# A change to a kernel

A Trainium2 kernel in raw Bass. Each change is traced through the code before it is run; then its result is given, and at the end why.

## The inputs

From the reference program:

~~~python
D_MODEL = 1024
BATCH = 1
SEQ = 256
DEPTH = 1
N_MEM = 256
NORM_EPS = 1e-6
NEG_INF = -1e30
MIX_WIDTH = D_MODEL
MOBA_WIDTH = MIX_WIDTH // 2
RET_WIDTH = MIX_WIDTH - MOBA_WIDTH
MOBA_HEAD_DIM = 64
MOBA_HEADS = MOBA_WIDTH // MOBA_HEAD_DIM
MOBA_BLOCK = 256
MOBA_TOPK = 3
MOBA_Q_BLOCK = 32
ROPE_THETA = 500000.0
ROPE_DIM = MOBA_HEAD_DIM // 4
RET_HEADS = 4
RET_V_DIM = RET_WIDTH // RET_HEADS
RET_QK_DIM = RET_V_DIM // 2
RET_CHUNK = 128
RET_THETA = 10000.0
CROSS_HEADS = 4
CROSS_HEAD_DIM = D_MODEL // CROSS_HEADS
D_FF = -(-8 * D_MODEL // (3 * 256)) * 256
W_MQ = MOBA_WIDTH
W_MK = MOBA_WIDTH
W_MV = MOBA_WIDTH
W_RQ = RET_HEADS * RET_QK_DIM
W_RK = RET_HEADS * RET_QK_DIM
W_RV = RET_WIDTH
W_RG = RET_WIDTH
IN_PROJ_WIDTH = W_MQ + W_MK + W_MV + W_RQ + W_RK + W_RV + W_RG
DEPTH_2 = 2
Q_BLOCK = 128
D_FF_2 = 4 * D_MODEL
N_EVEN = (DEPTH_2 + 1) // 2
N_ODD = DEPTH_2 // 2
A_HEADS = 8
A_HEAD_DIM = 64
A_WIDTH = A_HEADS * A_HEAD_DIM
A_ROT_DIM = A_HEAD_DIM // 4
def setup_inputs(seed=0):
    out = dict(first_inputs(seed))
    for name, value in second_inputs(seed + 1).items():
        if name != "x":
            out[name + "_2"] = value
    return out
def setup_inputs(seed=0):
    import zlib
    import numpy as np
    out = dict(_drawn_inputs(seed))
    spreads = {}
    factors = {'norm_mix_pre_2': 2.751,
     'norm_mix_post_2': 4.777,
     'norm_ffn_pre_2': 4.437,
     'norm_ffn_post_2': 4.962,
     'odd_q_norm_2': 8.0,
     'odd_kv_norm_2': 6.608}
    for name, (base, spread) in spreads.items():
        noise = np.random.default_rng([zlib.crc32(name.encode()), seed]).standard_normal(out[name].shape)
        drawn = base * np.exp(spread * noise) if base else spread * noise
        out[name] = __import__('jax').numpy.asarray(drawn.astype(out[name].dtype))
    for name, factor in factors.items():
        out[name] = (out[name] * factor).astype(out[name].dtype)
    return out
~~~

## The kernel

This version passes the check below. Parts that the changes do not touch are left out, as marked.

~~~python
from contextlib import ExitStack
import concourse.bass as bass
import numpy as np
from concourse import mybir
F32 = mybir.dt.float32
F32R = mybir.dt.float32r
I32 = mybir.dt.int32
ALU = mybir.AluOpType
ACT = mybir.ActivationFunctionType
AX = mybir.AxisListType.X
P = 128
SEQ, D = 256, 1024
TT = SEQ // P
KC = D // P
# ... lines 15 to 28 left out
TURNED = len(PRE)
# ... lines 30 to 65 left out
LATENTS = 4 + 4 * 5
# ... lines 67 to 73 left out
def block_kernel(nc, A, out):
    with ExitStack() as ctx:
        def sb(name, shape, dt=F32):
            return ctx.enter_context(nc.sbuf_tensor(name, shape, dt))
        def sem(name):
            return ctx.enter_context(nc.semaphore(name))
# ... lines 80 to 85 left out
        hT_hi, hT_lo = hT[:, :, 0, :], hT[:, :, 1, :]
# ... lines 87 to 105 left out
        PS = ctx.enter_context(nc.psum_tensor("PS", [P, 8, 512], F32))
# ... lines 107 to 109 left out
        flat = work[:].rearrange("p a b -> p (a b)")
# ... lines 111 to 119 left out
        def acc(t, width=None):
# ... lines 121 to 136 left out
        acc_copied = sem("acc_copied")
        tb_ready = sem("tb_ready")
        tb_high = sem("tb_high")
        tb_free = [sem(f"tb_free{i}") for i in range(4)]
# ... lines 141 to 149 left out
        class Steps:
            def __init__(self, eng, s):
                self.eng, self.s, self.n = eng, s, 0
            def mark(self, ins):
                self.n += 1
                ins.then_inc(self.s, 1)
            def wait(self):
                self.eng.wait_ge(self.s, self.n)
            def link(self, ins):
                self.mark(ins)
                self.wait()
        def out_banks(a, t):
            return PS[:, a.out_bank + t, :] if a.H * a.dv == 512 else acc(t).rearrange("p a b -> p (a b)")
        class Attention:
            def __init__(self, name, heads, dv, scale, causal_blocks, q, k, v):
                self.H, self.dv, self.scale, self.q, self.k, self.v = heads, dv, scale, q, k, v
                self.masked = causal_blocks
                self.out_bank, self.score_bank, self.prob_bank = 0, 4, 6
                self.cols = [(0, P), (P, 3 * P)] if causal_blocks else [(0, 2 * P), (2 * P, 4 * P)]
                self.mask = [causal[:, P:2 * P], causal[:]]
                width = self.cols[1][1]
                scored = 3 * width if causal_blocks else 0
                def slots(at, count):
                    return [flat[:, at + i * width:at + (i + 1) * width] for i in range(count)]
                self.paired = causal_blocks and heads == 8
                if self.paired:
                    self.E, self.ET = slots(0, 4), slots(4 * width, 4)
                else:
                    self.S, self.E, self.ET = slots(0, 3), slots(scored, 3), slots(scored + 3 * width, 2)
# ... lines 179 to 189 stand in the diff
            return lambda head, a, b: [tile[:, head, a:b]]
        zeros = gT_hi[:, 0:2, :].rearrange("p c m -> p (c m)")
        tok1 = region(0, TT, 3072)
        qT1, kT1 = region(6144, 4, SEQ), region(7168, 4, SEQ)
        rkT = tok1[:, 0, 0:1024].rearrange("p (h m) -> p h m", m=SEQ)
        rqT = tok1[:, 1, 0:512].rearrange("p (c m) -> p c m", m=SEQ)
        decay = region(9216, 4, 2 * P)
        sil = tok1[:, :, 2560:3072]
        mem = h[:]
        mix = tok1[:, :, 1536:2560]
        k_tok, q_tok, v_tok = h[:], region(2048, TT, D), region(4096, TT, D)
        kT2, qT2 = region(6144, KC, SEQ), region(8192, KC, SEQ)
        moba = Attention("moba", 8, 64, 64**-0.5, True, half_rows(qT1), half_rows(kT1),
# ... lines 203 to 219 left out
        dsa = Attention("dsa", 8, 64, 64**-0.5, True, half_rows(qT3), half_rows(kT3),
                        lambda head, s: vg_tok[:, s, 64 * head:64 * head + 64])
        dsa.out_bank = 2
        dsa.mask = [keep[:, 0:P], keep[:, P:3 * P]]
# ... lines 224 to 230 left out
        dsa.score_bank, dsa.prob_bank = 6, 4
        ret_scores, ret_decayed, ret_out = sem("ret_scores"), sem("ret_decayed"), sem("ret_out")
# ... lines 233 to 244 left out
        def index_head(b, j):
            t, heads = (0, 4) if b < 4 else (1, 2)
            return 2 * (heads * ((b - 4 * t) // 2) + j) + b % 2
        class Mlp:
            def __init__(self, name, chunks, cols, up_name, down_name, gated, rows, after):
                self.rows, self.after = rows, after
                self.summed = sem(name + "_summed")
# ... lines 252 to 257 left out
                self.part = sem(name + "_part")
                self.hid = sem(name + "_hid")
                self.turned = sem(name + "_turned")
                self.high = sem(name + "_high")
# ... lines 262 to 264 left out
            def rows_of(self, tile, c, t):
                at = self.blocks if c == self.n - 1 else 0
# ... lines 267 to 276 left out
        def pair_rows_of(m, tile, c, p):
            at = (m.blocks if c == m.n - 1 else 0) + 2 * p
# ... lines 279 to 281 left out
        ALL, LOW, HIGH = slice(0, P), slice(0, 64), slice(64, P)
# ... lines 283 to 286 left out
        def padded_heads(tile, first=0):
            count = tile.shape[1]
            blocks = slice(first, first + count // 2)
# ... lines 290 to 300 left out
        def by_head(cols):
            heads = cols.rearrange("p (h s d) -> p h s d", s=2, d=64)
# ... lines 303 to 310 left out
        def tb_done(eng, n):
            eng.wait_ge(tb_free[n % 4], n // 4 + 1)
# ... lines 313 to 482 left out
        def _(act):
# ... lines 484 to 511 left out
            def high_banks(count, dst, bank=None):
                for i in range(count):
                    act.wait_ge(tb_ready, n["tb"] + 1)
                    d, blocks = dst(i)
                    act.activation(d, PS[:, 4 + n["tb"] % 4 if bank is None else bank, 0:blocks * P].rearrange("p (b m) -> p b m", m=P),
                                   ACT.Copy).then_inc(tb_high, 1)
                    n["tb"] += 1
# ... lines 519 to 528 left out
            def plain_banks(count, dst, parity=0):
                for i in range(count):
                    if parity is None or i % 2 == parity:
                        act.wait_ge(tb_ready, n["tb"] + 1)
                        for place, rows, blocks in dst(i):
                            ins = act.activation(place, bank_part(n["tb"], rows, blocks), ACT.Copy)
# ... lines 535 to 542 left out
            def evict(t, dsts, stat):
                wait_acc(t)
                scale = by_rows(stat(t))
                for dst, src in dsts(t):
                    ins = act.activation(dst, src, ACT.Copy, scale=scale)
                ins.then_inc(acc_copied, 1)
# ... lines 549 to 585 left out
            def half_rows(tile, chunk):
                return lambda i: (tile[:, chunk:chunk + 4, token_cols(i)], 4)
# ... lines 588 to 632 left out
            def attention(a, heads=None, splits=True):
                for hd in heads or range(a.H):
# ... lines 635 to 638 left out
                    if hd >= 3:
                        act.wait_ge(a.turned, hd - 2)
                    for t in range(TT):
                        if a.masked:
                            act.wait_ge(a.maxed, TT * hd + t + 1)
                        c0, c1 = a.cols[t]
                        src = a.S[hd % 3][:, c0:c1] if a.masked else PS[:, a.score_bank + hd % 2, c0:c1]
                        ins = act.activation(a.E[hd % 3][:, c0:c1], src, ACT.Exp, bias=a.nb[:, hd, t:t + 1],
                                             scale=-1.0 if a.masked else a.scale, accum_out=a.sums[:, hd, t:t + 1])
                    ins.then_inc(a.probs, 1)
            def exponentials(a, pair):
                for hd in (2 * pair, 2 * pair + 1):
                    for t in range(TT):
                        act.wait_ge(a.maxed, TT * hd + t + 1)
                        place = a.E[hd % 4][:, slice(*a.cols[t])]
                        ins = act.activation(place, place, ACT.Exp, bias=a.nb[:, hd, t:t + 1], scale=-1.0, accum_out=a.sums[:, hd, t:t + 1])
                    ins.then_inc(a.probs, 1)
# ... lines 656 to 664 stand in the diff
                return whole(lambda t: tile[:, t, :].rearrange("p (a b) -> p a b", b=512))
            def mlp(m):
                def part(c, it=None, tiles=range(TT)):
                    for t in tiles:
                        if t == 0:
                            act.wait_ge(m.up_done, c + 1 if it is None else it + (c + 1))
                        else:
# ... lines 672 to 674 left out
                        act.activation(part_tile[:, t, 0:256], m.up_bank[t][:, 0:256], ACT.Silu, scale=scale).then_inc(m.part, 1)
                def high(c, it=None):
                    for t in range(TT):
                        k = 2 * c + t + 1
                        act.wait_ge(m.turned, k if it is None else it * 2 + k)
                        act.activation(m.rows_of(gT_hi, c, t),
                                       m.turn_bank[t][:, 0:m.cols].rearrange("p (b m) -> p b m", m=P), ACT.Copy).then_inc(m.high, 1)
# ... lines 682 to 704 left out
            def squared_mlp(m):
                def first_part(t):
# ... lines 707 to 710 left out
                    act.activation(part_tile[:, t, :], m.up_bank[t], ACT.Relu).then_inc(m.part, 1)
                def first_high():
                    for t in range(TT):
                        act.wait_ge(m.turned, t + 1)
                        act.activation(m.rows_of(gT_hi, 0, t), m.turn_bank[t].rearrange("p (b m) -> p b m", m=P), ACT.Copy).then_inc(m.high, 1)
                def high(c, it=None):
                    for p in range(2):
# ... lines 718 to 721 left out
                        act.activation(pair_rows_of(m, gT_hi, c, p), hidT[:, 2 * p:2 * p + 2, :], ACT.Copy).then_inc(m.high, 1)
                def part(c, it=None):
                    for p in range(2):
# ... lines 725 to 729 left out
                        act.activation(sumT[:, 2 * p:2 * p + 2, :], pair_half(p, 1), ACT.Copy).then_inc(m.part, 1)
# ... lines 731 to 763 left out
            at = 0
# ... lines 765 to 792 left out
            values = rows2(tok1[:, :, 2048:3072])
# ... lines 794 to 807 left out
            exponentials(moba, 0)
            split_to(n["used"] + 1)
            for pair in range(2):
                exponentials(moba, pair + 1)
                copy_odd(moba, pair)
            split_to(n["used"] + 2)
            evict(0, rows2(k_tok), mem_rows)
            exponentials(moba, 3)
# ... lines 816 to 823 stand in the diff
            plain_banks(2, tiles2(kT2))
            high_banks(2, half_rows(hT_hi, 4))
            plain_banks(2, lambda i: tiles2(kT2)(2 + i))
            act.wait_ge(ret_ss, TT)
            boundary(0, 4, False)
            group(4, rows2(q_tok), lambda t: rows_stat(0, t))
# ... lines 830 to 851 left out
            act.activation(idx_raw, PS[0:80, 4 + n["tb"] % 4, 0:SEQ], ACT.Copy).then_inc(tb_free[n["tb"] % 4], 1)
            n["tb"] += 1
            act.wait_ge(tb_ready, n["tb"] + 1)
            for t in range(TT):
                scale = by_rows(even_rows(t))
                raw = PS[:, 4 + n["tb"] % 4, P * t:P * t + 80]
                for i in range(2):
                    act.activation(ki_tok[:, t, 64 * i:64 * i + 64], raw[:, 0:64], ACT.Copy, scale=scale).then_inc(idx_copied, 1)
                act.activation(wi[:, t, :], raw[:, 64:80], ACT.Copy, scale=scale).then_inc(idx_copied, 1)
            act.sem_inc(tb_free[n["tb"] % 4], 1)
# ... lines 862 to 866 left out
            def index_relu(first, last):
                for b in range(first, last):
                    act.wait_ge(tb_ready, n["tb"] + 1)
                    act.activation(INDEX_HOME[b], PS[:, 4 + n["tb"] % 4, :], ACT.Relu).then_inc(tb_free[n["tb"] % 4], 1)
# ... lines 871 to 894 left out
            exponentials(dsa, 0)
            split_to(n["used"] + 1)
            for pair in range(2):
                exponentials(dsa, pair + 1)
                copy_odd(dsa, pair)
            evict(0, rows2(vg_tok), even_rows)
            exponentials(dsa, 3)
            evict(1, rows2(vg_tok), even_rows)
            copy_odd(dsa, 2)
            for t in range(TT):
# ... lines 905 to 912 stand in the diff
            split_to(n["used"] + 3)
            n["used"] += 4
            e = n["used"]
            n["copied"] += TT
            def square_latents(t):
                wait_acc(t)
# ... lines 919 to 921 left out
            def high_queries(t):
                high_banks(1, lambda i: (hT_hi[:, 0:3, token_cols(t)], 3))
            def high_keys(t):
                high_banks(1, lambda i: (hT_hi[:, 3:5, token_cols(t)], 2))
# ... lines 926 to 937 left out
            def copy_keys(g):
                act.wait_ge(keys_done, 2 * g + 1)
                for place, bank in key_places(g, 0):
                    ins = act.activation(place, bank, ACT.Copy)
                ins.then_inc(keys_copied, 1)
            def copy_values(g):
                act.wait_ge(values_done, g + 1)
                act.activation(v4[:, 0, 512 * g:512 * g + 512], PS[:, 2, :], ACT.Copy).then_inc(values_copied[0], 1)
# ... lines 946 to 953 left out
            act.dma_start(kT4[64:96, 1:16, :], kT4[64:96, 0:1, :].to_broadcast([32, 15, SEQ])).then_inc(rope_spread, 16)
# ... lines 955 to 984 left out
        def _(dve):
            steps = Steps(dve, dve_step)
            n = {"split": 0, "tb": 0, "high": 0, "copied": 0, "used": 0}
            def split(u, it=None, some=range(KC)):
# ... lines 989 to 992 left out
                for part, cols in enumerate(pieces(u)):
# ... lines 994 to 1000 left out
                    if col is None:
                        ins = dve.tensor_tensor(lo, raw, hi, ALU.subtract)
                    elif FIRST["ukv"] <= u < FIRST["odd_out"]:
                        for low, source, high in zip(by_part(lo), by_head(raw), by_part(hi)):
                            ins = dve.scalar_tensor_tensor(out=low, in0=source, scalar=gcol[:, col + TURNED * k:col + TURNED * k + 1],
                                                           in1=high, op0=ALU.mult, op1=ALU.subtract)
                    else:
                        ins = dve.scalar_tensor_tensor(out=lo, in0=raw, scalar=gcol[:, col + TURNED * k:col + TURNED * k + 1], in1=hi,
                                                       op0=ALU.mult, op1=ALU.subtract)
                if len(pieces(u)) - 1 in some:
                    ins.then_inc(w_low, 1)
# ... lines 1012 to 1019 left out
            def low_banks(count, dst, bank=None):
                for i in range(count):
                    n["high"] += 1
                    dve.wait_ge(tb_high, n["high"])
                    hi, lo, blocks = dst(i)
                    dve.tensor_tensor(lo, PS[:, 4 + n["tb"] % 4 if bank is None else bank, 0:blocks * P].rearrange("p (b m) -> p b m", m=P),
                                      hi.bitcast(F32), ALU.subtract).then_inc(tb_free[n["tb"] % 4], 1)
                    n["tb"] += 1
            def low_half(hi, lo, t, half, bank=None):
                part = (slice(0, P), slice(4 * half, 4 * half + 4), token_cols(t))
# ... lines 1030 to 1034 left out
            def plain_banks(count, dst, parity=1):
                for i in range(count):
                    if i % 2 == parity:
                        dve.wait_ge(tb_ready, n["tb"] + 1)
                        for place, rows, blocks in dst(i):
                            ins = dve.tensor_copy(place, bank_part(n["tb"], rows, blocks))
# ... lines 1041 to 1052 left out
            def rotate(rows, at, half, cos, sin, place=0):
                heads = rows.shape[2]
# ... lines 1055 to 1061 left out
                steps.wait()
# ... lines 1063 to 1088 left out
            def add_to_stream(b, t):
                stat = added(b, t)
                steps.wait()
                dve.wait_ge(rstd_ready, stat + 1)
                for i in range(2):
                    cols = slice(512 * i, 512 * i + 512)
                    dve.scalar_tensor_tensor(out=x[:, t, cols], in0=work[:, 2 * t + i, :], scalar=rstd[:, stat:stat + 1], in1=x[:, t, cols],
                                             op0=ALU.mult, op1=ALU.add).then_inc(x_ready, 1)
# ... lines 1097 to 1137 left out
            def attention(a, heads=None, splits=True, rows=None):
                def masked_max(hd):
                    dve.wait_ge(a.scores, hd + 1)
                    if hd >= 3:
                        dve.wait_ge(a.probs, hd - 2)
                    if a.masked:
                        for t in range(TT):
                            c0, c1 = a.cols[t]
# ... lines 1146 to 1148 left out
                    else:
                        steps.link(dve.tensor_reduce(a.mx[:, hd, :], PS[:, a.score_bank + hd % 2, :].rearrange("p (t s) -> p t s", t=TT),
                                                     AX, ALU.max))
                        dve.tensor_scalar(a.nb[:, hd, :], a.mx[:, hd, :], -a.scale, None, ALU.mult).then_inc(a.maxed, 1)
                def copy_turned(hd):
                    dve.wait_ge(a.turned, hd + 1)
                    if hd >= 2:
                        dve.wait_ge(a.summed, hd - 1)
                    dve.tensor_copy(a.ET[hd % 2], PS[:, a.prob_bank + hd % 2, 0:a.cols[1][1]]).then_inc(a.copied, 1)
# ... lines 1158 to 1166 left out
            def masked_maxima(a, pair):
                for hd in (2 * pair, 2 * pair + 1):
                    dve.wait_ge(a.scores, hd + 1)
                    if hd >= 4:
                        dve.wait_ge(a.turned, hd - 3)
                    for t in range(TT):
                        c0, c1 = a.cols[t]
# ... lines 1174 to 1184 stand in the diff
                if t == 0:
                    dve.wait_ge(a.summed, heads.stop)
                    steps.link(dve.reciprocal(a.sums[:, heads, :], a.sums[:, heads, :]))
                dve.tensor_tensor(dst[:, t, 512 * half:512 * half + 512].rearrange("p (h d) -> p h d", d=a.dv),
                                  PS[:, 2 * t + half, :].rearrange("p (h d) -> p h d", d=a.dv),
                                  a.sums[:, heads, t:t + 1].to_broadcast([P, a.H // 2, a.dv]), ALU.mult).then_inc(h_ready, 1)
            def out_rows(a, meanwhile=None, first=True):
                if first:
                    for t in range(TT):
                        low_half(hT_hi, hT_lo, t, 0)
                for t in range(TT):
                    normalise_half(a, h, t, 1)
                if meanwhile:
# ... lines 1198 to 1200 left out
            def normalise(a, dst):
                dve.wait_ge(a.summed, a.H)
                steps.link(dve.reciprocal(a.sums, a.sums))
                for t in range(TT):
                    dve.tensor_tensor(dst[:, t, 0:a.H * a.dv].rearrange("p (h d) -> p h d", d=a.dv),
                                      out_banks(a, t).rearrange("p (h d) -> p h d", d=a.dv),
                                      a.sums[:, :, t:t + 1].to_broadcast([P, a.H, a.dv]), ALU.mult).then_inc(h_ready, 1)
            def mlp(m):
                def act_part(c, it=None, tiles=range(TT)):
                    for t in tiles:
                        k = 2 * c + t + 1
                        dve.wait_ge(m.part, k if it is None else it * 2 + k)
                        dve.scalar_tensor_tensor(out=hidden[:, t, 0:256], in0=m.up_bank[t][:, 256:512],
                                                 scalar=rstd[:, m.stat(t):m.stat(t) + 1], in1=part_tile[:, t, 0:256],
                                                 op0=ALU.mult, op1=ALU.mult).then_inc(m.hid, 1)
                def low(c, it=None):
                    for t in range(TT):
                        k = 2 * c + t + 1
                        dve.wait_ge(m.high, k if it is None else it * 2 + k)
                        dve.tensor_tensor(m.rows_of(gT_lo, c, t),
                                          m.turn_bank[t][:, 0:m.cols].rearrange("p (b m) -> p b m", m=P),
                                          m.rows_of(gT_hi, c, t).bitcast(F32), ALU.subtract).then_inc(m.low, 1)
# ... lines 1223 to 1245 left out
            def squared_mlp(m):
                def first_part(t):
                    dve.wait_ge(m.part, t + 1)
                    dve.tensor_tensor(hidden[:, t, :], part_tile[:, t, :], part_tile[:, t, :], ALU.mult).then_inc(m.hid, 1)
                def first_low():
                    for t in range(TT):
                        dve.wait_ge(m.high, t + 1)
                        dve.tensor_tensor(m.rows_of(gT_lo, 0, t), m.turn_bank[t].rearrange("p (b m) -> p b m", m=P),
                                          m.rows_of(gT_hi, 0, t).bitcast(F32), ALU.subtract).then_inc(m.low, 1)
                def squares(c, it=None):
                    for p in range(2):
                        pair, done = slice(2 * p, 2 * p + 2), 2 * (c - 1) + p + 1
                        part = 2 * c + p + 1
                        dve.wait_ge(m.part, part if it is None else it * 2 + part)
                        dve.tensor_tensor(sumT[:, pair, :], pair_half(p, 0), sumT[:, pair, :], ALU.add).then_inc(m.summed, 1)
                        dve.wait_ge(m.summed, done if it is None else it * 2 + done)
                        dve.scalar_tensor_tensor(out=hidT[:, pair, :], in0=sumT[:, pair, :], scalar=0.0, in1=sumT[:, pair, :],
                                                 op0=ALU.max, op1=ALU.mult).then_inc(m.hid, 1)
                def low(c, it=None):
                    for p in range(2):
                        k = 2 * c + p + 1
                        dve.wait_ge(m.high, k if it is None else it * 2 + k)
                        dve.tensor_tensor(pair_rows_of(m, gT_lo, c, p), hidT[:, 2 * p:2 * p + 2, :],
                                          pair_rows_of(m, gT_hi, c, p).bitcast(F32), ALU.subtract).then_inc(m.low, 1)
# ... lines 1270 to 1296 left out
            def angles():
# ... lines 1298 to 1302 left out
                steps.wait()
                for s in range(2):
                    steps.mark(dve.tensor_scalar(k[:, :, s, :], a[:, :, s, :], 0.5 / np.pi, 0.25 * s, ALU.mult, ALU.add))
                steps.wait()
# ... lines 1307 to 1313 left out
            def half_rows(chunk):
                return lambda i: (hT_hi[:, chunk:chunk + 4, token_cols(i)], hT_lo[:, chunk:chunk + 4, token_cols(i)], 4)
# ... lines 1316 to 1337 left out
            split_to(n["used"])
            dve.wait_ge(padded, 1)
            plain_banks(2, turned_r)
            split_to(n["used"] + 3)
            n["used"] += 4
            n["copied"] += TT
# ... lines 1344 to 1359 stand in the diff
                    dve.wait_ge(ret_out, hd - 1)
# ... lines 1361 to 1368 stand in the diff
                dve.tensor_reduce(ssq[:, RETENTION + 4 * t:RETENTION + 4 * t + 4], work[:, 4 + t, :].rearrange("p (h d) -> p h d", d=128), AX, ALU.add)\
                    .then_inc(ret_ss, 1)
            dve.wait_ge(ret_rstd, 1)
            dve.wait_ge(gate_ready, 1)
            for t in range(TT):
                for hd in range(4):
                    cols, stat = slice(128 * hd, 128 * hd + 128), RETENTION + 4 * t + hd
                    ins = dve.scalar_tensor_tensor(out=mix[:, t, 512 + cols.start:512 + cols.stop], in0=PS[:, 2 + t, cols],
                                                   scalar=rstd[:, stat:stat + 1], in1=sil[:, t, cols], op0=ALU.mult, op1=ALU.mult)
                ins.then_inc(h_ready, 1)
            plain_banks(2, tiles2(kT2))
            low_banks(2, half_rows(4))
# ... lines 1381 to 1408 left out
            def index_sum(first, last):
                for b in range(first, last):
                    t = 0 if b < 4 else 1
                    c0, c1 = dsa.cols[t]
                    heads, width = (4, P) if t == 0 else (2, 2 * P)
# ... lines 1414 to 1423 left out
            def largest(t):
                m8 = dsa.mx.rearrange("p h t -> p (h t)")[:, 0:8]
                c0, c1 = dsa.cols[t]
# ... lines 1427 to 1454 left out
            steps.link(dve.tensor_scalar(keep, left, -2e38, MASKED, ALU.is_gt, ALU.mult))
            for tile, mask in zip(dsa.mask, moba.mask):
                steps.mark(dve.tensor_tensor(tile, tile, mask, ALU.add))
            dve.wait_ge(acc_copied, n["copied"])
            for t in range(TT):
                dve.tensor_tensor(cx_tok[:, t, 0:512], cx_tok[:, t, 0:512], cx_tok[:, t, 512:1024], ALU.mult).then_inc(h_ready, 1)
            split_to(n["used"] + 3)
            n["used"] += 4
            n["copied"] += TT
            plain_banks(2, paired(uT))
# ... lines 1465 to 1485 stand in the diff
            split_to(n["used"] + 3)
            n["used"] += 4
            e = n["used"]
            n["copied"] += TT
            def copy_queries(t):
                dve.wait_ge(ss_ready, LATENTS + 2 * t + 1)
                dve.tensor_copy(d_tok[:, t, 0:384], PS[:, 2 * t, 0:384]).then_inc(latent_ready, 1)
            def copy_latents(t):
                s, key = rows_stat(4, t), LATENTS + 2 * t
                dve.wait_ge(rstd_ready, key + 1)
                dve.tensor_scalar(d_tok[:, t, 384:640], PS[:, 2 * t + 1, 0:256], rstd[:, key:key + 1], None, ALU.mult)
                dve.tensor_scalar(d_tok[:, t, 640:672], PS[:, 2 * t + 1, 256:288], rstd[:, s:s + 1], None, ALU.mult)\
# ... lines 1498 to 1505 left out
            def copy_keys(g):
                dve.wait_ge(keys_done, 2 * g + 2)
                for place, bank in key_places(g, 1):
                    ins = dve.tensor_copy(place, bank)
                ins.then_inc(keys_copied, 1)
# ... lines 1511 to 1530 left out
            dve.wait_ge(tb_high, n["high"] + 1)
            dve.tensor_copy(kT4[64:96, 0, :], PS[64:96, 4 + n["tb"] % 4, 2 * P:4 * P]).then_inc(rope_copied, 1)
# ... lines 1533 to 1565 left out
        def _(pe):
            n = {"u": 0, "tb": 0, "h": 0, "copied": 0, "x": 0}
            def products(u, t, kc0, kcs, widths, bank, first, last, hi, lo, fresh=False, it=None, between=None, banks=None):
# ... lines 1569 to 1572 left out
                for i, (rows, w) in enumerate(((hi, w_hi), (lo, w_hi), (hi, w_lo))):
                    if fresh and i == 2:
                        split_ready(u, it)
                    for k in range(kcs):
# ... lines 1577 to 1579 left out
                        for j, width in enumerate(widths):
                            if banks is None or j in banks:
                                at = k * total + sum(widths[:j])
# ... lines 1583 to 1594 left out
            def project(units, kcs, widths, hi=hT_hi, lo=hT_lo, kc0=0, copies=0, banks=0, rows=None, hooks=None, chunks=None, order=None,
                        second=None, update=False):
                before, hooks, turned_rows = n["copied"], hooks or {}, set()
                for t, j in order or [(t, j) for t in range(TT) for j in range(units)]:
                    if (t, j) in hooks:
                        hooks[t, j]()
                    if j == 0 and before:
                        pe.wait_ge(acc_copied, before - 1 + t)
                    kc = kc0 + j * kcs
                    if chunks:
                        kc %= chunks
                    for half in range(kc // 4, (kc + kcs - 1) // 4 + 1):
                        if rows is not None and (t, half) not in turned_rows:
                            tb_done(pe, rows(t, half) if callable(rows) else rows + 2 * t + half)
                            turned_rows.add((t, half))
                    between = {place[2:]: run for place, run in hooks.items() if place[:2] == (t, j)}
                    place = (n["u"] + j, t, kc, kcs, widths, lambda t, i: PS[:, banks + 2 * t + i, :], j == 0, j == units - 1, hi, lo)
                    if second and (t, j) == (0, 0):
                        products(*place, fresh=True, banks=[0])
                        second()
                        mm = products(*place, banks=[1])
                    elif update and (t, j) == (1, units - 1):
                        products(*place, between=between, banks=[0]).then_inc(acc_bank, 1)
                        mm = products(*place, banks=[1])
                    else:
                        mm = products(*place, fresh=t == 0, between=between)
                    if t == 1:
                        mm.then_inc(w_used, 1)
                    elif j == units - 1:
                        mm.then_inc(acc_half, 1)
                n["u"] += units
                n["copied"] += copies
# ... lines 1627 to 1643 left out
            def turn(sources, rows=P, bank=None):
# ... lines 1645 to 1648 left out
                mm.then_inc(tb_ready, 1)
                n["tb"] += 1
            def turned(count):
                for i in range(count):
                    tb_done(pe, n["tb"] - count + i)
# ... lines 1654 to 1667 left out
            def attention(a, heads=None, rows=None, free=None):
                def scores(hd):
                    if hd >= 2:
                        if a.masked:
                            pe.wait_ge(a.maxed, TT * (hd - 1))
                        else:
                            pe.wait_ge(a.probs, hd - 1)
                    for t in range(TT):
                        c0, c1 = a.cols[t]
                        pairs = list(zip(a.q(hd, t * P, (t + 1) * P), a.k(hd, 0, c1 - c0)))
                        for i, (q, k) in enumerate(pairs):
                            mm = pe.matmul(PS[:, a.score_bank + hd % 2, c0:c1], q, k, start=i == 0, stop=i == len(pairs) - 1)
                    mm.then_inc(a.scores, 1)
                def turn_probs(hd):
                    pe.wait_ge(a.probs, hd + 1)
# ... lines 1683 to 1686 left out
                    mm.then_inc(a.turned, 1)
                def values(hd):
                    pe.wait_ge(a.copied, hd + 1)
                    for t in range(TT):
                        c0, c1 = a.cols[t]
                        blocks = (c1 - c0) // P
                        for s in range(blocks):
                            mm = pe.matmul(out_banks(a, t)[:, hd * a.dv:(hd + 1) * a.dv], a.ET[hd % 2][:, c0 + s * P:c0 + (s + 1) * P],
                                           a.v(hd, s), start=s == 0, stop=s == blocks - 1)
                    mm.then_inc(a.summed, 1)
                for hd in heads or range(a.H + 3):
# ... lines 1698 to 1703 left out
                    if hd >= 3:
                        values(hd - 3)
                    if rows is not None and hd == a.H + 1:
                        turn_half(rows, 0)
            def paired_scores(a, pair):
                if pair >= 1:
                    pe.wait_ge(a.maxed, TT * 2 * pair)
                for t in range(TT):
                    c0, c1 = a.cols[t]
                    for hd in (2 * pair, 2 * pair + 1):
                        (q,), (k,) = a.q(hd, t * P, (t + 1) * P), a.k(hd, 0, c1 - c0)
                        mm = pe.matmul(PS[:, a.score_bank + hd % 2, c0:c1], q, k, start=True, stop=True)
                mm.then_inc(a.scores, 2)
# ... lines 1717 to 1724 stand in the diff
                        mm = pe.transpose(PS[:, a.prob_bank + hd % 2, b * P:(b + 1) * P], a.E[hd % 4][:, b * P:(b + 1) * P], ident[:])
                    mm.then_inc(a.turned, 1)
# ... lines 1727 to 1738 stand in the diff
                    wait_h()
                    turn([tile[:, t, at + P * b:at + P * (b + 1)] for b in range(4)])
            def out_project(tile, **more):
# ... lines 1742 to 1755 stand in the diff
                        for i, b in enumerate(blocks):
# ... lines 1757 to 1769 stand in the diff
                def up_bank(t, _):
                    return m.up_bank[t]
                def down_bank(t, i):
                    return PS[:, 2 * t + i, :]
                def up(c, it=None, first=False):
                    if not first:
# ... lines 1776 to 1794 left out
                def turn_hidden(c, it=None):
                    for t in range(TT):
# ... lines 1797 to 1800 left out
                        mm.then_inc(m.turned, 1)
# ... lines 1802 to 1822 left out
                def part(c, j, t, between=None):
# ... lines 1824 to 1849 left out
            def squared_mlp(m, behind=None, between=None):
                assert m.rows == n["tb"] - 2
                def up_block(u, j, b):
                    s = u % RING
                    for i in range(4):
                        k, at = 4 * j + i, 512 * i + P * b
# ... lines 1856 to 1901 left out
                def up(c, it=None):
                    u = m.u0 + 4 * c - 2
                    for j in range(2):
                        high_ready(u + j, it)
                        split_ready(u + j, it)
                        for b in range(4):
                            if j == 0 and b % 2 == 0:
                                summed = 2 * (c - 2) + b // 2 + 1
                                pe.wait_ge(m.summed, summed if it is None else it * 2 + summed)
# ... lines 1911 to 1932 left out
                def part(c, j, t, between=None):
# ... lines 1934 to 1967 left out
            def tile0():
# ... lines 1969 to 1976 left out
            wide = [512, 512]
# ... lines 1978 to 1996 left out
            def turns_and_scores(a, pair, later):
                paired_turns(a, pair)
                paired_scores(a, later)
            def moba_scores():
                turned(6)
                paired_scores(moba, 0)
            by_unit = [(t, j) for j in range(4) for t in range(TT)]
            project(4, 2, wide, gT_hi, gT_lo, copies=2, rows=n["tb"] - 6, order=by_unit,
                    hooks={(1, 1): moba_scores, (0, 2): lambda: paired_scores(moba, 1), (1, 2): lambda: turns_and_scores(moba, 0, 2),
                           (0, 3): lambda: paired_turns(moba, 1), (1, 3): lambda: paired_scores(moba, 3)})
            paired_turns(moba, 2)
            pe.wait_ge(acc_copied, n["copied"] - 1)
            paired_values(moba, 0)
# ... lines 2010 to 2018 stand in the diff
                turn_half(mix, 512)
                turn_rows(k_tok, False, [1])
                tb_done(pe, n["tb"] - 4)
            mixed = n["tb"] + 3
            project(4, 2, wide, update=True, hooks={(0, 2): rest_of_rows, (1, 0): lambda: tb_done(pe, mixed), (1, 2): tile0})
            project(4, 2, wide, copies=2, rows=n["tb"] - 2, hooks={(0, 3): tile1})
# ... lines 2025 to 2027 left out
            def cross_scores():
                turned(4)
                attention(cross, [0])
            project(4, 2, wide, gT_hi, gT_lo, copies=2, order=by_unit,
                    hooks={(0, 1): query_rows, (0, 3): cross_scores, (1, 3): lambda: attention(cross, [1])})
# ... lines 2033 to 2052 left out
            def turn_back():
# ... lines 2054 to 2057 left out
                mm.then_inc(tb_ready, 2)
# ... lines 2059 to 2063 left out
            def index_products(first, last):
                for b in range(first, last, 2):
                    t = 0 if b < 4 else 1
                    heads, width = (4, P) if t == 0 else (2, 2 * P)
# ... lines 2068 to 2074 left out
                    mm.then_inc(tb_ready, 2)
# ... lines 2076 to 2095 left out
            turn_gate(0)
            paired_turns(dsa, 2)
            copied()
            turn_gate(1)
            paired_values(dsa, 0)
            paired_values(dsa, 1)
            paired_turns(dsa, 3)
# ... lines 2103 to 2109 stand in the diff
            def turn_queries(t):
                pe.wait_ge(latent_ready, 1 + t)
                turn([d_tok[:, t, P * b:P * (b + 1)] for b in range(3)])
            def turn_latents(t):
                pe.wait_ge(acc_copied, n["down"] + 1 + t)
                latent = [d_tok[:, t, P * b:P * (b + 1)] for b in range(3, 5)]
                if t == 0:
# ... lines 2117 to 2136 left out
            def keys(g):
                u = n["u"]
                high_ready(u)
                for bank in range(2):
                    for p in range(2):
                        pair = 2 * bank + p
# ... lines 2143 to 2294 left out
~~~

## The check

Each version is built for the chip and then run in the instruction-level simulator with its race detector on. The run must end, and the outputs must be finite and agree with the reference within bounds. A version can fail by a data race, a semaphore race, a deadlock, NaN or inf, wrong values, a read of memory that it has not written, or a refusal by the build. The simulator fills memory that was never written with NaN and refuses most reads of bytes that still belong to an earlier tile.

## Change 1, to the kernel above

~~~diff
--- before.py
+++ after.py
@@ -179,11 +179,20 @@
                 self.scores = sem(name + "_scores")
                 self.maxed = sem(name + "_maxed")
                 self.probs = sem(name + "_probs")
+                self.normed = sem(name + "_normed")
                 self.turned = sem(name + "_turned")
                 self.copied = sem(name + "_copied")
                 self.odd_copied = sem(name + "_odd_copied")
                 self.summed = sem(name + "_summed")
                 self.mx, self.nb, self.sums = (tile[:, 0:heads, :] for tile in row_stats)
+        def result_bank(a, b):
+            return PS[:, a.out_bank + b, :].rearrange("p (c m) -> p c m", m=SEQ)
+        def result_rows(tile, b):
+            return tile[:, 2 * b:2 * b + 2, :]
+        def pair_of_heads(a, pair):
+            width = a.cols[1][1]
+            at = 2 * width * (pair % 2)
+            return flat[:, at:at + 2 * width].rearrange("p (h c) -> p h c", c=width)
         def half_rows(tile):
             return lambda head, a, b: [tile[64 * (head % 2):64 * (head % 2) + 64, head // 2, a:b]]
         def head_rows(tile):
@@ -656,9 +665,15 @@
             def copy_odd(a, pair):
                 hd = 2 * pair + 1
                 act.wait_ge(a.turned, hd + 1)
-                if hd >= 4:
-                    act.wait_ge(a.summed, hd - 3)
+                if pair == 2:
+                    act.wait_ge(a.summed, 1)
+                elif pair == 3:
+                    act.wait_ge(tb_ready, n["tb"] + 1)
                 act.activation(a.ET[hd % 4], PS[:, a.prob_bank + hd % 2, 0:a.cols[1][1]], ACT.Copy).then_inc(a.odd_copied, 1)
+            def high_result(a, b):
+                act.wait_ge(tb_ready, n["tb"] + 1)
+                act.activation(result_rows(hT_hi, b), result_bank(a, b), ACT.Copy).then_inc(tb_high, 1)
+                n["tb"] += 1
             def whole(tile, width=512):
                 return lambda t: [(tile(t), acc(t) if width == 512 else acc(t, width))]
             def rows2(tile):
@@ -816,8 +831,9 @@
             evict(1, rows2(k_tok), mem_rows)
             copy_odd(moba, 2)
             copy_odd(moba, 3)
+            high_result(moba, 0)
             split_to(n["used"] + 3)
-            high_banks(2, half_rows(hT_hi, 0))
+            high_result(moba, 1)
             for t in range(TT):
                 act.wait_ge(ret_out, 4)
                 act.activation(work[:, 4 + t, :], PS[:, 2 + t, :], ACT.Square).then_inc(ret_sq, 1)
@@ -905,8 +921,9 @@
                 act.wait_ge(conv_ready, t + 1)
                 act.activation(hT_hi[:, 4:8, token_cols(t)], y_conv[:, :, token_cols(t)], ACT.Copy).then_inc(conv_high, 1)
             copy_odd(dsa, 3)
+            high_result(dsa, 0)
             split_to(n["used"] + 2)
-            high_banks(2, lambda i: (hT_hi[:, 0:4, i * P:(i + 1) * P], 4))
+            high_result(dsa, 1)
             boundary(3, 4, ahead=1, squares=False)
             squared_mlp(mlps[0])
             boundary_after(4, mlps[0])
@@ -1174,11 +1191,27 @@
                         dve.tensor_tensor_reduce(
                             out=a.E[hd % 4][:, c0:c1], in0=PS[:, a.score_bank + hd % 2, c0:c1], in1=a.mask[t], scale=-a.scale,
                             scalar=-PICKED, op0=ALU.add, op1=ALU.min, accum_out=a.nb[:, hd, t:t + 1]).then_inc(a.maxed, 1)
+            def divide(a, pair):
+                heads, probs = slice(2 * pair, 2 * pair + 2), pair_of_heads(a, pair)
+                dve.wait_ge(a.probs, heads.stop)
+                steps.link(dve.reciprocal(a.sums[:, heads, :], a.sums[:, heads, :]))
+                for t in range(TT):
+                    part = probs[:, :, slice(*a.cols[t])]
+                    ins = dve.tensor_tensor(part, part, a.sums[:, heads, t:t + 1].to_broadcast([P, 2, a.cols[t][1] - a.cols[t][0]]), ALU.mult)
+                ins.then_inc(a.normed, 1)
+            def low_result(a, b):
+                n["high"] += 1
+                dve.wait_ge(tb_high, n["high"])
+                dve.tensor_tensor(result_rows(hT_lo, b), result_bank(a, b), result_rows(hT_hi, b).bitcast(F32),
+                                  ALU.subtract).then_inc(tb_free[n["tb"] % 4], 1)
+                n["tb"] += 1
             def copy_even(a, pair):
                 hd = 2 * pair
                 dve.wait_ge(a.turned, hd + 1)
-                if hd >= 4:
-                    dve.wait_ge(a.summed, hd - 3)
+                if pair == 2:
+                    dve.wait_ge(a.summed, 1)
+                elif pair == 3:
+                    dve.wait_ge(tb_ready, n["tb"] + 1)
                 dve.tensor_copy(a.ET[hd % 4], PS[:, a.prob_bank + hd % 2, 0:a.cols[1][1]]).then_inc(a.copied, 1)
             def normalise_half(a, dst, t, half):
                 heads = slice(half * a.H // 2, (half + 1) * a.H // 2)
@@ -1344,16 +1377,19 @@
             masked_maxima(moba, 0)
             split_to(n["used"])
             masked_maxima(moba, 1)
+            divide(moba, 0)
             split_to(n["used"] + 1)
             copy_even(moba, 0)
             masked_maxima(moba, 2)
+            divide(moba, 1)
             copy_even(moba, 1)
+            divide(moba, 2)
             split_to(n["used"] + 2)
             masked_maxima(moba, 3)
             copy_even(moba, 2)
+            divide(moba, 3)
             copy_even(moba, 3)
             dve.wait_ge(decay_loaded, 16)
-            normalise(moba, mix)
             for hd in range(4):
                 dve.wait_ge(ret_scores, hd + 1)
                 if hd >= 2:
@@ -1361,8 +1397,8 @@
                 for c0, c1 in ((0, 2 * P), (2 * P, 3 * P)):
                     ins = dve.tensor_tensor(work[:, hd % 2, c0:c1], PS[:, 4 + hd % 2, c0:c1], decay[:, hd, 0:c1 - c0], ALU.mult)
                 ins.then_inc(ret_decayed, 1)
-                if hd == 1:
-                    low_banks(2, half_rows(0))
+                if hd < TT:
+                    low_result(moba, hd)
             split_to(n["used"] + 3)
             for t in range(TT):
                 dve.wait_ge(ret_sq, t + 1)
@@ -1465,21 +1501,25 @@
             split_to(n["used"])
             masked_maxima(dsa, 0)
             masked_maxima(dsa, 1)
+            divide(dsa, 0)
             copy_even(dsa, 0)
             split_to(n["used"] + 1)
             masked_maxima(dsa, 2)
+            divide(dsa, 1)
             copy_even(dsa, 1)
+            divide(dsa, 2)
             masked_maxima(dsa, 3)
             copy_even(dsa, 2)
+            divide(dsa, 3)
             for t in range(TT):
                 dve.wait_ge(gate_turned, t + 1)
                 dve.wait_ge(convolved, 1)
                 dve.tensor_tensor(y_conv[:, :, token_cols(t)], PS[:, t, :].rearrange("p (b m) -> p b m", m=P), y_conv[:, :, token_cols(t)],
                                   ALU.mult).then_inc(conv_ready, 1)
             copy_even(dsa, 3)
-            normalise(dsa, h)
+            low_result(dsa, 0)
             split_to(n["used"] + 2)
-            low_banks(2, lambda i: (hT_hi[:, 0:4, i * P:(i + 1) * P], hT_lo[:, 0:4, i * P:(i + 1) * P], 4))
+            low_result(dsa, 1)
             boundary(3, 4, ahead=1)
             squared_mlp(mlps[0])
             boundary_after(4, mlps[0])
@@ -1717,8 +1757,8 @@
             def copied_turn(a, hd):
                 pe.wait_ge(a.odd_copied if hd % 2 else a.copied, hd // 2 + 1)
             def paired_turns(a, pair):
+                pe.wait_ge(a.normed, pair + 1)
                 for hd in (2 * pair, 2 * pair + 1):
-                    pe.wait_ge(a.probs, hd + 1)
                     if hd >= 2:
                         copied_turn(a, hd - 2)
                     for b in range(3):
@@ -1727,12 +1767,17 @@
             def paired_values(a, pair):
                 for hd in (2 * pair, 2 * pair + 1):
                     copied_turn(a, hd)
-                    for t in range(TT):
-                        c0, c1 = a.cols[t]
-                        blocks = (c1 - c0) // P
-                        for s in range(blocks):
-                            mm = pe.matmul(out_banks(a, t)[:, hd * a.dv:(hd + 1) * a.dv], a.ET[hd % 4][:, c0 + s * P:c0 + (s + 1) * P],
-                                           a.v(hd, s), start=s == 0, stop=s == blocks - 1)
+                if pair % 2:
+                    tb_done(pe, n["tb"] - 4)
+                for s in range(2):
+                    for i, half in enumerate((LOW, HIGH)):
+                        hd = 2 * pair + i
+                        mm = pe.matmul(result_bank(a, pair // 2)[half, pair % 2, P * s:SEQ], a.v(hd, s), a.ET[hd % 4][:, 2 * P * s:SEQ + P * s],
+                                       start=s == 0, stop=s == 1)
+                if pair % 2:
+                    mm.then_inc(tb_ready, 1)
+                    n["tb"] += 1
+                else:
                     mm.then_inc(a.summed, 1)
             def turn_half(tile, at):
                 for t in range(TT):
@@ -1742,14 +1787,14 @@
                 at = n["tb"] - 2
                 project(4, 2, wide, update=True, rows=lambda t, half: at + 2 * half + t, second=lambda: pe.wait_ge(h_ready, n["h"] + 1),
                         hooks={(0, 1): lambda: turn_half(tile, 512), (1, 2): tile0}, **more)
-            def retention(meanwhile):
-                def scores(hd):
-                    if hd >= 2:
-                        pe.wait_ge(ret_decayed, hd - 1)
-                    for s, (c0, c1) in enumerate(((0, 2 * P), (2 * P, 3 * P))):
-                        mm = pe.matmul(PS[:, 4 + hd % 2, c0:c1], rkT[:, hd, s * P:(s + 1) * P], rqT[:, hd // 2, s * P:SEQ],
-                                       start=True, stop=True)
-                    mm.then_inc(ret_scores, 1)
+            def retention_scores(hd):
+                if hd >= 2:
+                    pe.wait_ge(ret_decayed, hd - 1)
+                for s, (c0, c1) in enumerate(((0, 2 * P), (2 * P, 3 * P))):
+                    mm = pe.matmul(PS[:, 4 + hd % 2, c0:c1], rkT[:, hd, s * P:(s + 1) * P], rqT[:, hd // 2, s * P:SEQ],
+                                   start=True, stop=True)
+                mm.then_inc(ret_scores, 1)
+            def retention():
                 def values(hd):
                     pe.wait_ge(ret_decayed, hd + 1)
                     for t, blocks in enumerate(((0,), (1, 2))):
@@ -1757,13 +1802,10 @@
                             mm = pe.matmul(PS[:, 2 + t, hd * P:(hd + 1) * P], work[:, hd % 2, b * P:(b + 1) * P],
                                            tok1[:, i, 2048 + P * hd:2048 + P * (hd + 1)], start=i == 0, stop=i == len(blocks) - 1)
                     mm.then_inc(ret_out, 1)
-                for hd in range(5):
-                    if hd < 4:
-                        scores(hd)
-                    if hd == 1:
-                        meanwhile()
-                    if hd >= 1:
-                        values(hd - 1)
+                for hd in range(4):
+                    if hd >= 1 and hd < 3:
+                        retention_scores(hd + 1)
+                    values(hd)
             def mlp(m, behind=None, between=None):
                 assert m.rows == n["tb"] - 2
                 kcu = m.blocks // 2
@@ -2010,9 +2052,11 @@
             paired_values(moba, 1)
             paired_turns(moba, 3)
             paired_values(moba, 2)
+            for hd in range(2):
+                retention_scores(hd)
             paired_values(moba, 3)
             copied()
-            retention(lambda: turn_half(mix, 0))
+            retention()
             turned(2)
             def rest_of_rows():
                 turn_rows(k_tok, False, [0])
@@ -2103,7 +2147,7 @@
             paired_values(dsa, 2)
             paired_values(dsa, 3)
             pe.wait_ge(conv_low, TT)
-            project(4, 2, wide, update=True, kc0=4, chunks=KC, hooks={(1, 0): lambda: turn_half(h, 0), (0, 2): lambda: turned(2), (1, 3): tile0},
+            project(4, 2, wide, update=True, kc0=4, chunks=KC, hooks={(1, 0): lambda: turned(2), (1, 3): tile0},
                     order=[(0, 0), (0, 1), (1, 0), (0, 2), (0, 3), (1, 1), (1, 2), (1, 3)])
             squared_mlp(mlps[0], tile0)
             rows = n["tb"] - 2
~~~

### Trace

1. Hunks in order.
- Attention gains `normed`. `result_bank`, `result_rows` and `pair_of_heads` are new views of PSUM, hT and `flat`.
- ACT: `copy_odd` waits on `summed` 1 for pair 2 and `tb_ready` for pair 3. `high_result` is new; it replaces `high_banks` for moba and dsa.
- DVE: `divide` and `low_result` are new and `copy_even` changes like `copy_odd`. `normalise` and `low_banks` go for both attentions.
- PE: `paired_turns` waits on `normed`. `paired_values` is rewritten with V stationary.
- `retention` is split, with its scores 0 and 1 moved before `paired_values(moba, 3)`. Both `turn_half(..., 0)` calls go, and dsa's `turned(2)` moves from hook (0,2) to (1,0).

2. Value product shapes. An ET slot holds 0:128 = queries 0 by keys 0, 128:256 = queries 1 by keys 0, and 256:384 = queries 1 by keys 1. `a.ET[hd % 4][:, 2 * P * s:SEQ + P * s]` is 0:256 for s=0 and 256:384 for s=1. The outputs `P * s:SEQ` are 0:256 and 128:256. V is [128, 64], so the output has 64 partitions, LOW or HIGH. Key block 0 reaches all queries and block 1 only the second tile, as causality wants. Each operand contracts over 128 key partitions.

3. Do the interleaved groups destroy each other's written-bits? The order is LOW s0 start, HIGH s0 start, LOW s1, HIGH s1. The Trainium skill's PSUM page limits the clear to the bank times the quadrants written: LOW is quadrants 0-1, HIGH 2-3. The HIGH start therefore leaves LOW's bits set, and s1 adds. Pair 1's start in the same bank clears the bits of pair 0's columns, but pair 0 is finished and the data stays. Columns 0:128 never see `stop`, and on hardware that flag has no effect.

4. Layout. Pair p lands in bank `out_bank + p // 2`, c = p % 2, partitions 64i+d. `result_rows(tile, b)` takes chunks 2b and 2b+1, so chunk = p and feature = 128p + 64i + d, exactly what turning columns 0:512 gave. Both shapes are [P, 2, 256]. `low_result` has one PSUM input and one SBUF input, which is legal.

5. `divide`. Pair 2 gives at = 0, which is E[0], E[1] for heads 4, 5. Pair 3 gives 768, E[2] and E[3]. The partition is the query, so multiplying by the reciprocal row sum before the transpose equals dividing afterwards. It waits `a.probs >= heads.stop`, so the exponentials and accumulator outputs are finished. `steps.link` waits between the reciprocal and its use. Sums slices of different pairs are disjoint.

6. Does PE still wait for everything before turning? `pe.wait_ge(a.normed, pair + 1)`: divide increments once per pair, and the DVE had waited for both heads' probabilities. Rewriting E[0] for head 4 waits for `turned` 1, head 5 for 2, both after divide 0.

7. ET reuse. Copies of heads 4 and 5 overwrite slots 0 and 1, read by values 0, whose last matmul brings `summed` to 1. Copies 6 and 7 overwrite slots 2 and 3, read by values 1, which now increments `tb_ready`. The wait is `n["tb"] + 1` with the consumers' counter unchanged since the place where two turned banks were formerly consumed. Each attention still contributes two tb numbers: two `turn` calls become pairs 1 and 3. `low_result` increments `tb_free` of the same slots, so the later turns' counts match. `tb_done(pe, n["tb"] - 4)` names earlier turns; the printed moba path has `turned(6)` for them.

8. Moba deadlock search.
- Turns 0 need divide 0, which follows maxima 1; PE issued scores 1 at (0,2), before (1,2). Scores 2 need `maxed` 8: met.
- Turns 1 at (0,3) need divide 1, behind maxima 2, which needs scores 2 from (1,2): met.
- Scores 3 need `maxed` 12: met. Turns 2 need divide 2, which needs `exponentials` pair 2 on ACT, behind copy_odd 0 and `turned` 2: met.
- Turns 3 need divide 3, behind maxima 3 and copy_even 2 (`turned` 5, `summed` 1), and exponentials 3, behind evict 0. All precede turns 3 on PE. There is no cycle.

9. Retention's early scores go to banks 4 and 5, where the score reads of heads 6 and 7 happen. PE has passed `normed` 4, which implies `probs` 8, hence `maxed` 16, so those reads are complete. Then values 0; scores 2 on `ret_decayed` 1; values 1; scores 3 on 2; values 2; values 3. DVE trip 2 wants `ret_scores` 3 and `ret_out` 1, both reachable; trip 3 wants 4 and 2. DVE writes work[0:2], overlapping E[0] to E[2]; copy_even 3 had waited `turned` 7. The writer of `rkT` sits mostly in left-out lines; `turned(6)` comes before these scores in program order.

10. Output banks. Moba uses banks 0 and 1, freed by `acc_copied` at `copied - 1`. Retention's value banks 2 and 3 still follow `copied()`. The next project writes bank 0 after `turned(2)`, which waits for both `low_result` increments. ACT and DVE share each result bank only through `tb_high`, so no collision. hT writes follow `tb_ready` from PE, whose older hT readers precede in matmul order.

11. dsa uses banks 2 and 3, after `copied()`; the gate uses 0 and 1. The project's (0,0) and (0,1) touch banks 0 and 1 and chunks 4..7. (1,0) would overwrite banks 2 and 3, but its hook is `turned(2)`, which waits for the low results. Units 2 and 3 read chunks 0..3 later.

12. Can the moved `turned(2)` starve a split? (1,0) gives the first `w_used` of this project, and now needs `high_result(dsa, 1)` behind `split_to(n["used"] + 2)`. The body of `split_to` is left out. In moba, `used` to `used + 2` are reached while the concurrent project runs, and dsa's calls sit alike, around the vg evictions that end its project. That pattern ties `used + 2` to units already consumed, though the printed lines do not prove it.

13. `h_ready`: each removed `normalise` gave two increments and each removed `turn_half(..., 0)` took two `wait_h` calls, so later waits still match their increments. The rows that `normalise` wrote to columns 0:512 of `mix` and `h` lose their reader along with the writer.

14. Operand legality: V as stationary has 64 columns, and HIGH output starts at partition 64, a permitted column tile. `work` is used by DVE without a bitcast, unlike hT_hi, which suggests plain fp32 operands; the declarations are left out.

15. Weighing: no printed line yields a fault. The riskiest new access is the dsa project's write to banks 2 and 3 over the results, closed by `(1, 0): lambda: turned(2)`. What remains is the hidden split wait and the operand type. The forecast is a pass.

Verdict before the run: it passes the check (chance of passing: 83 in 100).

### Result

The version passed the check.

## Why change 1 passed

A near version failed with a data race:

~~~text
PsumBankConflict: PSUM bank conflict (core 0): PE WRITE(PS) and the earlier Activation READ(PS) both use PSUM bank 2, partitions 0-31, and nothing orders them: the earlier instruction is Activation instruction #427 and engine PE is only synchronized with Activation instructions through #426.
Prior Instruction I-1281 : ACT Activation wait:S[tb_ready]>=68 out=[dt.float32r@hT_set:[[4096, 128], [512, 2], [1, 256]]] in=[dt.float32@PS_set+1024:[[4096, 128], [1, 512]], 0, 1, 0] func=ActivationFunctionType.Copy  update:S[tb_high]++1
[cut]
~~~

From that version to this one:

~~~diff
--- before.py
+++ after.py
@@ -2148,5 +2148,5 @@
             paired_values(dsa, 3)
             pe.wait_ge(conv_low, TT)
-            project(4, 2, wide, update=True, kc0=4, chunks=KC, hooks={(0, 2): lambda: turned(2), (1, 3): tile0},
+            project(4, 2, wide, update=True, kc0=4, chunks=KC, hooks={(1, 0): lambda: turned(2), (1, 3): tile0},
                     order=[(0, 0), (0, 1), (1, 0), (0, 2), (0, 3), (1, 1), (1, 2), (1, 3)])
             squared_mlp(mlps[0], tile0)
~~~

The most fragile place is dsa's result in banks 2 and 3. `dsa.out_bank = 2`, so `result_bank(dsa, 0)` is bank 2 and `result_bank(dsa, 1)` is bank 3. The following `project` writes `PS[:, banks + 2 * t + i, :]`, which for t = 1 is banks 2 and 3, and its order puts (1, 0) third. `pe.wait_ge(conv_low, TT)` covers the convolution's rows, but not the reads of dsa's result in banks 2 and 3.

In this version `(1, 0): lambda: turned(2)` runs before that first write. It waits for the `tb_free` increments of both `low_result` calls, and each of those follows `high_result` through `tb_high`.

The near version held `turned(2)` at (0, 2), one place after (1, 0). Its message names I-1281, an Activation Copy reading `PS_set+1024` (2 × 512, bank 2) into `hT_set` as [2, 256] per partition, with update `tb_high`. That is the shape of `high_result(dsa, 0)`. The PE writer is likely the first matmul of (1, 0), since the message gives no instruction id for it. PE was synchronized with Activation only through #426, and the read is #427.

The deciding rule is stated by the message (same bank and partitions, nothing orders them) and by the Trainium skill's PSUM page: engines must be kept apart per bank and quadrant.

The trace in hindsight. The forecast was right. Step 11 decided it: (1,0) "would overwrite banks 2 and 3, but its hook is `turned(2)`"; step 15 named the same access, and the near version's run confirms it. Step 12 rested on the left-out body of `split_to`; the pass settles that the moved wait starves no split here. Step 14's operand types and step 9's writer of `rkT` also rested on left-out lines. The pass settles them for the checker; the message shows `hT_set` as float32r and `PS_set` as float32. Chip behaviour: not run.

To carry over. When attention results move to PSUM banks that the next projection also writes, find the first (t, j) in its `order` that reaches those banks, and check that the wait for the last reader of each bank runs before that entry's first write to it, not merely before the rows are consumed.
